# RWKV and attention block followed by a product-key expert layer

A Trainium2 kernel in Tile, and a series of changes to it. Each change is traced through the code, then its result is given.

`products` streams weight halves through `half()`, multiplies rounded and remainder parts on the tensor engine, and hands the r, k, v and q, k, v results to `rwkv` or `attn` generators in `live`, which are stepped between its yields. `output` projects their results in `mh` and `ml`, after which `queries` and `scores` score the keys. `hidden` then computes 128 blocks of expert activations, while `both_choices`, `tables` and `scatter` pick experts, build the gates in `gate_d` and send gated rows to `rows_d`. The last phase reads these rows back in blocks, gathers expert values and adds products into the eight PSUM groups `acc`; a runtime loop covers any extra blocks. Data dependencies on tiles order the engines, and a tagged tile waits until a slot of its tag is released by its readers.

## The inputs

The reference program's inputs, by name, type and shape:

~~~text
x: float32 [1, 256, 2048]
norm1_g: float32 [1, 2048]
w_in: float32 [1, 2048, 6592]
rwkv_mu: float32 [1, 3520]
rwkv_w0: float32 [1, 1024]
rwkv_w2: float32 [1, 96, 1024]
rwkv_a0: float32 [1, 1024]
rwkv_a2: float32 [1, 96, 1024]
rwkv_g2: float32 [1, 256, 1024]
rwkv_k_k: float32 [1, 1024]
rwkv_k_a: float32 [1, 1024]
rwkv_r_k: float32 [1, 16, 64]
rwkv_ln_g: float32 [1, 1024]
rwkv_ln_b: float32 [1, 1024]
w_out: float32 [1, 2048, 2048]
norm2_g: float32 [1, 2048]
peer_wq: float32 [1, 2048, 2048]
peer_sub_keys: float32 [1, 8, 2, 128, 128]
peer_u: float32 [1, 16384, 2048]
peer_v: float32 [1, 16384, 2048]
final_g: float32 [2048]
~~~

## The kernel

This version passes the check below. Parts that the changes do not touch are left out, as marked.

~~~python
import math
from contextlib import ExitStack
import numpy as np
import concourse.bass as bass
import concourse.tile as tile
from concourse import mybir
from concourse._compat import with_exitstack
F32 = mybir.dt.float32
F32R = mybir.dt.float32r
BF16 = mybir.dt.bfloat16
I32 = mybir.dt.int32
U32 = mybir.dt.uint32
AF = mybir.ActivationFunctionType
ALU = mybir.AluOpType
AX = mybir.AxisListType
PSUM = bass.MemoryType.PSUM
DRAM = bass.MemoryType.DRAM
P = 128
S = 256
D = 2048
KT = D // P
HK = KT // 2
AH = 8
RJ = 8
CH = 64
NC = S // CH
LOR = 96
EPS = 1e-6
GN_EPS = 64 * 1e-5
CDEC = math.exp(-0.5)
NKEY = 128
TOPK = 16
NEXP = NKEY * NKEY
BIG = -1e30
C_N1, C_N2, C_NF = 0, 16, 32
C_MR, C_MK, C_MV, C_MW, C_MA, C_MG = 48, 56, 64, 72, 73, 74
C_W0, C_A0, C_KK, C_KA, C_RK, C_LG, C_LB = 76, 84, 92, 100, 108, 116, 124
NCOL = 132
K_ID, K_BO, K_ONE = 0, 128, 256
K_MSK = 384
K_LV = K_MSK + 320
K_M1T = K_LV + 6 * 128
K_HM = K_M1T + 128
K_RS = K_HM + 128
K_AL = K_RS + NC * (CH + 1)
K_IO = K_AL + 512
K_E = K_IO + 128
K_SU = K_E + 128
NK = K_SU + 128
C0, C1, MID, DN = 28, 28, 52, 2
B1, BM = C0 * 128, (C0 + C1) * 128
BT = BM + 128 * 128
ROW = 257
# ... lines 54 to 82 left out
def col128(a):
    return np.asarray(a).reshape(-1, P).T
def blocks(w, width):
    n = w.shape[1] // width
    return np.ascontiguousarray(w.reshape(2, HK, P, n, width).transpose(3, 0, 2, 1, 4))
def pack(x, norm1_g, w_in, rwkv_mu, rwkv_w0, rwkv_w2, rwkv_a0, rwkv_a2, rwkv_g2,
         rwkv_k_k, rwkv_k_a, rwkv_r_k, rwkv_ln_g, rwkv_ln_b, w_out, norm2_g,
         peer_wq, peer_sub_keys, peer_u, peer_v, final_g):
    A = lambda a: np.asarray(a)
# ... lines 92 to 125 left out
_INS = ["x", "cols", "consts", "w_lora", "w_gate", "w_rkv", "w_qkv", "w2", "a2", "g2",
        "x_rows", "final_g", "w_out", "wq", "sk", "u", "v"]
@with_exitstack
def block_kernel(ctx: ExitStack, tc: tile.TileContext, x, cols, consts, w_lora, w_gate, w_rkv, w_qkv,
# ... lines 130 to 132 left out
    T = S
    BW = 8 * S
    SYNC = mybir.DependencyInfo(mybir.DependencyClass.Sync, mybir.DependencyReason.DATA)
    cp = ctx.enter_context(tc.tile_pool(name="cp", bufs=1))
    dp = ctx.enter_context(tc.tile_pool(name="dp", bufs=1, space=DRAM))
    raws = ctx.enter_context(tc.tile_pool(name="raws", bufs=3))
    spl = ctx.enter_context(tc.tile_pool(name="spl", bufs=2))
    mp = ctx.enter_context(tc.tile_pool(name="mp", bufs=1))
    gate_d = dp.tile([P, KT, BW], F32, name="gate_d")
    rows_d = dp.tile([BT + NEXP, ROW], F32, name="rows_d")
    h_d = dp.tile([S, D], F32, name="h_d")
    def cc(base, j=0):
        return cs[:, base + j:base + j + 1]
    halves = []
    for i in range(2):
        halves += [(w_lora[m, i].rearrange("p k c -> p (k c)"), HK * LOR) for m in range(2)]
    for w, n in ((w_gate, 2), (w_rkv, 3 * RJ), (w_qkv, 3 * AH)):
        halves += [(w[m, i].rearrange("p k c -> p (k c)"), HK * P) for m in range(n) for i in range(2)]
    KP = (4, 5, 6, 7, 0, 1, 2, 3)
    halves += [(w_out[m, i].rearrange("p k c -> p (k c)"), 1024) for m in range(4) for i in KP]
    if stage >= 3:
        halves += [(wq[m, i].rearrange("p k c -> p (k c)"), HK * P) for m in range(KT) for i in range(2)]
        halves += [(u[m, i].rearrange("p k c -> p (k c)"), HK * P) for m in range(NKEY) for i in range(2)]
        halves += [(v[:, m, i * 1024:(i + 1) * 1024], HK * P) for m in range(NKEY - DN, NKEY) for i in range(2)]
    state = {"next": 0, "ready": [], "pools": [spl]}
    def prefetch():
        if state["next"] >= len(halves):
            return
        src, n = halves[state["next"]]
        state["next"] += 1
        raw = raws.tile([P, HK * P], F32, tag="raw", name="raw")
        nc.sync.dma_start(raw[:, :n], src)
# ... lines 165 to 167 left out
        else:
            hi = pool.tile([P, HK * P], F32R, tag="whi", name="whi")
            lo = pool.tile([P, HK * P], F32R, tag="wlo", name="wlo")
        nc.scalar.activation(hi[:, :n], raw[:, :n], AF.Copy)
        state["dve"] = nc.vector.tensor_tensor(lo[:, :n], raw[:, :n], hi[:, :n].bitcast(F32), op=ALU.subtract)
        state["ready"].append((hi, lo))
    def half():
        while len(state["ready"]) < 2 and state["next"] < len(halves):
            prefetch()
        return state["ready"].pop(0)
    def gemm_half(ps, width, xh, xl, kts, first, last):
        hi, lo = half()
        for k, kt in enumerate(kts):
            a, b = hi[:, k * width:(k + 1) * width], lo[:, k * width:(k + 1) * width]
            nc.tensor.matmul(ps, a, xh(kt), start=first and k == 0, stop=False)
            nc.tensor.matmul(ps, a, xl(kt), start=False, stop=False)
            state["mm"] = nc.tensor.matmul(ps, b, xh(kt), start=False, stop=last and k == HK - 1)
            if k % 4 == 3:
                yield
    def together(pss, width, xh, xl):
        for i in range(2):
            for ps in pss:
                yield from gemm_half(ps, width, xh, xl, range(i * HK, (i + 1) * HK), i == 0, i == 1)
    def gemm(ps, width, xh, xl):
        for i in range(2):
            yield from gemm_half(ps, width, xh, xl, range(i * HK, (i + 1) * HK), i == 0, i == 1)
    def gemm_wide(ps, xk):
        for i in range(2):
            hi, lo = half()
            for k in range(HK):
                x_ = xk(i * HK + k)
                nc.tensor.matmul(ps.rearrange("p z t -> p (z t)"), hi[:, k * P:(k + 1) * P],
                                 x_.rearrange("p z t -> p (z t)"), start=i + k == 0, stop=False, skip_group_check=True)
                state["mm"] = nc.tensor.matmul(ps[:, 0, :], lo[:, k * P:(k + 1) * P], x_[:, 0, :], start=False,
                                               stop=i == 1 and k == HK - 1, skip_group_check=True)
                if k % 4 == 3:
                    yield
    def split(hi, lo, src):
        nc.scalar.activation(hi, src, AF.Copy)
        nc.vector.tensor_tensor(lo, src, hi.bitcast(F32), op=ALU.subtract)
    def split_scaled(hi, lo, src, col):
        nc.scalar.activation(hi, src, AF.Copy, scale=col)
        nc.vector.scalar_tensor_tensor(lo, src, col, hi.bitcast(F32), op0=ALU.mult, op1=ALU.subtract)
    TW = NC * (CH + 1)
    XB = 2
    RING = {"x": 4, "e": 12, "n": 6, "r": 3, "k": 3, "v": 3, "y": 2, "b": 2}
    def tmp(name, ring="e"):
        return w1.tile([P, TW], F32, tag="t" + ring, bufs=RING[ring], name=name)
    eps_t = cp.tile([P, 1], F32, name="eps_t")
    nc.vector.memset(eps_t, EPS)
    warm1 = cp.tile([P, 1], F32, name="warm1")
    nc.scalar.activation(warm1, eps_t, AF.Sqrt)
    cs = cp.tile([P, NCOL], F32, name="cs")
    nc.sync.dma_start(cs, cols)
    xT = mp.tile([P, KT, S], F32, tag="mh", name="xT")
    ml = mp.tile([P, KT, S], F32R, tag="ml", name="ml")
# ... lines 224 to 229 left out
    kb = cp.tile([P, 384], F32, name="kb")
    ident, bones, ones = kb[:, 0:128], kb[:, 128:256], kb[:, 256:384]
    xps = ExitStack()
    xp = xps.enter_context(tc.tile_pool(name="xp", bufs=1))
    ph1 = ExitStack()
    p1 = ph1.enter_context(tc.tile_pool(name="p1", bufs=1))
    w1 = ph1.enter_context(tc.tile_pool(name="w1", bufs=1))
    pps = ExitStack()
    pp = pps.enter_context(tc.tile_pool(name="pp", bufs=1, space=PSUM))
    BANKS = {"gm": 2, "mm": 1, "pw": 1, "px": 1, "pc": 1, "ch": 2}
    def bank(tag, shape=None):
        return pp.tile(shape or [P, S], F32, tag=tag, bufs=BANKS[tag], name="ps_" + tag)
    xh = xp.tile([P, KT, S], F32R, tag="xh", name="xh")
    xl = xp.tile([P, KT, S], F32R, tag="xl", name="xl")
    xhk, xlk = (lambda kt: xh[:, kt, :]), (lambda kt: xl[:, kt, :])
    rstd1 = p1.tile([P, S], F32, name="rstd1")
    for kt in range(KT):
        split_scaled(xh[:, kt, :], xl[:, kt, :], xT[:, kt, :], cc(C_N1, kt))
    def spread(dst, sums, make):
        ps = bank("mm")
        for t in range(2):
            r_ = make([P, 2])
            nc.vector.tensor_reduce(r_[:, 0:1], sums[t], axis=AX.X, op=ALU.add)
            nc.scalar.activation(r_[:, 0:1], r_[:, 0:1], AF.Sqrt, scale=1.0 / D, bias=eps_t)
            nc.vector.reciprocal(r_[:, 1:2], r_[:, 0:1])
            dg = make([P, P])
            nc.vector.tensor_scalar(dg, ident, r_[:, 1:2], None, op0=ALU.mult)
            yield
            nc.tensor.matmul(ps[:, t * P:(t + 1) * P], ones, dg, start=(t == 0), stop=(t == 1), skip_group_check=True)
        nc.scalar.activation(dst, ps, AF.Copy)
# ... lines 260 to 264 left out
    def first_norm():
        ps = bank("mm")
        with tc.issue_after(state["mm"].ins):
            nc.tensor.matmul(ps, ones, rstd1, start=True, stop=True)
        sd1 = tmp("sd1", "x")[:, :S]
        nc.scalar.activation(sd1, ps, AF.Sqrt, scale=1.0 / D, bias=eps_t)
        nc.vector.reciprocal(rstd1, sd1)
    mh = mp.tile([P, KT, S], F32R, tag="mh", name="mh")
    kr = p1.tile([P, NK - 384], F32, name="kr")
    def kc(base, n):
        return kr[:, base - 384:base - 384 + n]
    bo64 = p1.tile([P, P], F32, name="bo64")
    gneps = p1.tile([P, 1], F32, name="gneps")
    nc.vector.memset(gneps, GN_EPS)
    lor = p1.tile([P, 4, S], F32, name="lor")
    zt = p1.tile([P, ROW], F32, name="zt")
    nc.gpsimd.memset(zt, 0.0)
    wms = [p1.tile([P, NC, P], F32, name=f"wm{i}") for i in range(1, 6)]
    for w in wms:
        nc.gpsimd.memset(w, 0.0)
    W = lambda name, shape, bufs=1: w1.tile(shape, F32, tag=name, bufs=bufs, name=name)
    def c4(t):
        return t.rearrange("p (c t) -> p c t", c=NC)
# ... lines 288 to 292 left out
    idb = ident.unsqueeze(1).to_broadcast([P, NC, 128])
    def bd(dst, src):
        nc.gpsimd.tensor_tensor(dst.rearrange("p c (h t) -> p c h t", h=2),
                                src.unsqueeze(2).to_broadcast([P, NC, 2, CH]), hm4, op=ALU.mult)
    def mixed(ps, width, mucol, dst):
        ext = tmp("ext", "x")[:, :S + 1]
        nc.gpsimd.memset(ext[:width, 0:1], 0.0)
        nc.vector.tensor_tensor(ext[:width, 1:], ps[:width], rstd1[:width], op=ALU.mult)
        df = tmp("df", "x")[:, :S]
        nc.gpsimd.tensor_tensor(df[:width], ext[:width, :S], ext[:width, 1:], op=ALU.subtract)
        nc.vector.scalar_tensor_tensor(dst, df[:width], mucol[:width], ext[:width, 1:], op0=ALU.mult, op1=ALU.add)
    def rwkv(j, r, k, vv):
# ... lines 305 to 383 left out
        M = W("M", [P, NC, 320], 2)
# ... lines 385 to 395 left out
        XT = W("XT", [P, NC, 128], 2)
# ... lines 397 to 408 left out
        for i in range(1, 6):
# ... lines 410 to 415 left out
            X = W("X", [P, NC, 128], XB)
# ... lines 417 to 430 left out
        Z = None
        for c in range(NC):
# ... lines 433 to 451 left out
            if c < NC - 1:
# ... lines 453 to 463 left out
                Z = Zn
# ... lines 465 to 498 left out
    def attn(h, qkv):
        scale = P ** -0.5
        slope = 2.0 ** (-(h + 1.0))
        while tokens["m"] < 1:
            yield
        tokens["m"] -= 1
        R = W("M", [P, NC, 320], 2).rearrange("p a b -> p (a b)")
        pT = R[:, 0:512].rearrange("p (a q) -> p a q", a=2)
        vt = R[:, 512:768].rearrange("p (a b) -> p a b", a=2)
        z, e = R[:, 768:1024], R[:, 1024:1280]
        pv = bank("pc", [P, 2, P])
        for i in range(2):
            nc.tensor.transpose(pv[:, i, :], qkv[2][:, i * P:(i + 1) * P], ident)
        nc.scalar.activation(vt, pv, AF.Copy)
        yield
        for t in range(2):
            n = (t + 1) * P
            ps = bank("ch")
            nc.tensor.matmul(ps[:, :n], qkv[0][:, t * P:(t + 1) * P], qkv[1][:, :n], start=True, stop=True)
            nc.vector.scalar_tensor_tensor(z[:, :n], kc(K_AL + t * S, n), slope / scale, ps[:, :n],
                                           op0=ALU.mult, op1=ALU.add)
            mx = W("mx", [P, 1], 3)
            nc.vector.tensor_reduce(mx, z[:, :n], axis=AX.X, op=ALU.max)
            nm = W("nm", [P, 1], 3)
            nc.vector.tensor_scalar(nm, mx, -scale, None, op0=ALU.mult)
            sm = W("sm", [P, 1], 3)
            nc.scalar.activation(e[:, :n], z[:, :n], AF.Exp, scale=scale, bias=nm, accum_out=sm)
            yield
            ri = W("ari", [P, 1], 3)
            nc.vector.reciprocal(ri, sm)
            nc.vector.tensor_scalar(e[:, :n], e[:, :n], ri, None, op0=ALU.mult)
            yield
            pe = bank("pc", [P, 2, P])
            for i in range(t + 1):
                nc.tensor.transpose(pe[:, i, :], e[:, i * P:(i + 1) * P], ident)
            nc.scalar.activation(pT[:, 0:t + 1, t * P:(t + 1) * P], pe[:, 0:t + 1, :], AF.Copy)
        yield
        po = bank("mm")
        nc.tensor.matmul(po, vt[:, 0, :], pT[:, 0, :], start=True, stop=False)
        nc.tensor.matmul(po[:, P:], vt[:, 1, :], pT[:, 1, P:], start=False, stop=True)
        split(mh[:, h, :], ml[:, h, :], po)
        if "at" in dbg:
            at = tmp("at", "n")[:, :S]
            nc.scalar.activation(at, po, AF.Copy)
            nc.sync.dma_start(dbg["at"][:, h, :], at)
        tokens["m"] += 1
        yield
# ... lines 546 to 549 left out
    def clear(n):
        for _ in range(n):
            i = len(zero)
            if i < BT // P // 8:
                zero.append(nc.sync.dma_start(gv[:, 8 * i:8 * i + 8, :], zt.unsqueeze(1).to_broadcast([P, 8, ROW])))
    def products():
# ... lines 556 to 561 left out
        nc.vector.tensor_scalar(bo64, bones, 1.0 / 64, None, op0=ALU.mult)
        psg = [bank("ch", [P, S]) for _ in range(2)]
        yield from gemm(psg[0], P, xhk, xlk)
        for n, _ in enumerate(gemm(psg[1], P, xhk, xlk)):
            if n == 1:
                first_norm()
# ... lines 568 to 570 left out
            yield
        mixed(psg[1], P, cc(C_MG, 1), lor[:, 3, :])
        state["pools"] = [spl, spl, spare[0]]
        for j in range(RJ):
            while len(live) > 4:
                step_all()
            got = []
            for i, mu in enumerate((C_MR, C_MK, C_MV)):
                ps = bank("gm")
                yield from gemm(ps, P, xhk, xlk)
                dst = tmp("rkv"[i], "rkv"[i])[:, :S]
                mixed(ps, P, cc(mu, j), dst)
                if j == 0 and i == 0:
                    nc.scalar.activation(lor[:, 2:4, :], lor[:, 2:4, :], AF.Sigmoid)
                    nc.scalar.activation(lor[:LOR, 0, :], lor[:LOR, 0, :], AF.Tanh)
                got.append(dst)
            live.append(rwkv(j, *got))
            clear(2)
        state["pools"] = [spl]
        for h in range(AH):
            while len(live) > 4:
                step_all()
            got = []
            for i in range(3):
                ps = bank("gm")
                yield from gemm(ps, P, xhk, xlk)
                dst = tmp("qkv"[i] + "a", "rkv"[i])[:, :S]
                nc.vector.tensor_tensor(dst, ps, rstd1, op=ALU.mult)
                got.append(dst)
            live.append(attn(h, got))
            clear(1)
    def step_all(most=4):
        for g in list(live[:most]):
            if next(g, 0) == 0:
                live.remove(g)
    def deal(main):
        for _ in main:
            step_all()
    deal(products())
    def output():
        for m in range(4):
            pss = [bank("gm" if m % 2 == 0 else ("pw", "px")[t], [P, 512]) for t in range(2)]
            for n, kp in enumerate(KP):
                if m == 0 and n == 4:
                    yield "attention"
                hi, lo = half()
# ... lines 617 to 641 left out
    ap_ = ctx.enter_context(tc.tile_pool(name="ap", bufs=16))
    spl3 = ctx.enter_context(tc.tile_pool(name="spl3", bufs=1))
    state["pools"] = [spl, spl, spl3]
    sps = ExitStack()
    sp = sps.enter_context(tc.tile_pool(name="sp", bufs=1))
    def big(name, dt=F32, shape=None):
        t = ap_.tile([P, BW], dt, tag="A", name=name)
        if shape is None:
            return t
        n = shape[0] * shape[1]
        return t[:, :n].rearrange("p (a b) -> p a b", a=shape[0])
    def chunked(name, n, width, dt=F32):
        per = BW // width
        tiles = [big(f"{name}{i}", dt, (min(per, n - i * per), width)) for i in range(-(-n // per))]
        return lambda k: tiles[k // per][:, k % per, :]
    def small(name, dt=F32):
        return sp.tile([P, S], dt, tag="s", bufs=4, name=name)
# ... lines 659 to 664 left out
    ssq = sp.tile([P, 2, 4], F32, name="ssq")
    def turned(m):
        for kk in range(4 * m, 4 * m + 4):
            ps = bank("mm")
            for t in range(2):
                nc.tensor.transpose(ps[:, t * P:(t + 1) * P], ht[t][:, kk * P:(kk + 1) * P], ident)
            nc.scalar.activation(hg(kk), ps, AF.Copy, scale=cc(C_N2, kk))
            split(yhk(kk), ylk(kk), hg(kk))
            yield
# ... lines 674 to 686 left out
    if "h" in dbg:
        for t in range(2):
            nc.sync.dma_start(dbg["h"][t], ht[t])
    if stage < 3:
        sps.close()
        pps.close()
        return
    rstd2 = sp.tile([P, S], F32, name="rstd2")
    live.append(spread(rstd2, [ssq[:, t, :] for t in range(2)], lambda sh: small("sp2")[:, :sh[1]]))
    iota = sp.tile([P, P], F32, name="iota")
    nc.sync.dma_start(iota, consts[:, K_IO:K_IO + P])
    nx = [mp.tile([P, HK, 2, S], F32R, tag=tag, name="nx") for tag in ("mh", "ml")]
    nk = lambda kt: nx[kt // HK][:, kt % HK]
    sck = [chunked(f"sc{t}", 16, NKEY) for t in range(2)]
    def scores(b, ps):
        skb = sp.tile([P, NKEY], F32, tag="skb", bufs=2, name="skb")
        nc.gpsimd.dma_start(skb, sk[:, b, :])
        qt = small("qt")
        nc.vector.tensor_tensor(qt, ps, rstd2, op=ALU.mult)
        xn = small("xn")
        nc.vector.tensor_tensor(xn, hg(b), rstd2, op=ALU.mult)
        split(nk(b)[:, 0, :], nk(b)[:, 1, :], xn)
        yield
        ps = bank("pc", [P, 2, NKEY])
        for t in range(2):
            nc.tensor.matmul(ps[:, t, :], qt[:, t * P:(t + 1) * P], skb, start=(t == 0),
                             stop=(t == 1), skip_group_check=True)
        for t in range(2):
            nc.scalar.activation(sck[t](b), ps[:, t, :], AF.Copy)
        scored["n"] = b + 1
        yield
    def top16(vals, idx, src, scratch):
        nc.vector.max(out=vals[:, 0:8], in_=src)
        nc.vector.max_index(out=idx[:, 0:8], in_max=vals[:, 0:8], in_values=src)
        nc.vector.match_replace(out=scratch, in_to_replace=vals[:, 0:8], in_values=src, imm_value=-3.0e38)
        nc.vector.max(out=vals[:, 8:16], in_=scratch)
        nc.vector.max_index(out=idx[:, 8:16], in_max=vals[:, 8:16], in_values=scratch)
# ... lines 724 to 728 left out
    def firsts():
        for b in range(16):
            for t in (1, 0):
                while scored["n"] <= b:
                    yield 0
                scr = small("scr")
                top16(sv_of(t)[:, b, :], si_of(t)[:, b, :], sck[t](b), scr[:, :NKEY])
                yield 1.6
    scored, finding = {"n": 0}, firsts()
    def queries():
        for b in range(16):
            ps = bank("gm")
            yield from gemm(ps, P, yhk, ylk)
            live.append(scores(b, ps))
    credit = 0.0
    for _ in queries():
        step_all()
        credit = min(credit + 0.3, 2.0)
        if credit > 0:
            credit -= next(finding, 0)
    while live:
        step_all()
    def choose(t):
        tk, sv, si = tks[t], sv_of(t), si_of(t)
        sif = tk[:, 512:768].rearrange("p (a k) -> p a k", a=16)
        m = lambda i: tk[:, 768 + i * P:768 + (i + 1) * P].rearrange("p (h k) -> p h k", h=8)
        best, bi, e, kx, kf = m(0), m(1).bitcast(U32), m(2), m(3).bitcast(U32), m(4)
        pk = big("pick")
        pick, tr = (pk[:, 384 * i:384 * i + 384].rearrange("p (a b) -> p a b", a=3) for i in range(2))
        m3 = lambda i: pick[:, i, :].rearrange("p (h k) -> p h k", h=8)
        nc.vector.tensor_copy(sif, si)
        sv4 = sv.rearrange("p (h z) k -> p h z k", z=2)
        sif4 = sif.rearrange("p (h z) k -> p h z k", z=2)
        oh = big("oh")[:, 0:1024].rearrange("p (h s k) -> p h s k", h=4, s=16)
        for h in range(0, 8, 4):
            nc.vector.tensor_tensor(oh, sv4[:, h:h + 4, 0, :].unsqueeze(3).to_broadcast(b4),
                                    sv4[:, h:h + 4, 1, :].unsqueeze(2).to_broadcast(b4), op=ALU.add)
            yield 1.2
            for q in range(4):
                scr = small("scr")
                top16(best[:, h + q, :], bi[:, h + q, :], oh[:, q].rearrange("p a b -> p (a b)"), scr)
                yield 2.2
        nc.vector.tensor_tensor(e, best, best[:, :, 0:1].to_broadcast([P, 8, 16]), op=ALU.subtract)
        nc.scalar.activation(e, e, AF.Exp)
        sm = sp.tile([P, 8, 1], F32, tag="sm", bufs=2, name="sm")
        yield 0.3
        nc.vector.tensor_reduce(sm, e, axis=AX.X, op=ALU.add)
        nc.vector.reciprocal(sm, sm)
        nc.vector.tensor_tensor(m3(2), e, sm.to_broadcast([P, 8, 16]), op=ALU.mult)
        yield 0.7
        for z in (1, 0):
            if z == 0:
                nc.vector.tensor_scalar(kx, bi, 4, None, op0=ALU.logical_shift_right)
            else:
                nc.vector.tensor_scalar(kx, bi, 15, None, op0=ALU.bitwise_and)
            nc.vector.tensor_copy(kf, kx)
            for h in range(0, 8, 4):
                hs = slice(h, h + 4)
                nc.vector.tensor_tensor(oh, kf[:, hs].unsqueeze(3).to_broadcast(b4),
                                        iota[:, 0:16].unsqueeze(1).unsqueeze(1).to_broadcast(b4), op=ALU.is_equal)
                yield 1.2
                nc.vector.tensor_tensor(oh, oh, sif4[:, hs, z, :].unsqueeze(2).to_broadcast(b4), op=ALU.mult)
                yield 1.2
                nc.vector.tensor_reduce(m3(z)[:, hs], oh, axis=AX.X, op=ALU.add)
                yield 1.2
        pt = bank("mm", [P, 3, P])
        for i in range(3):
            nc.tensor.transpose(pt[:, i, :], pick[:, i, :], ident)
        yield 0.3
        nc.scalar.activation(tr, pt, AF.Copy)
        chosen[t] = tr
        yield 0.1
    NB = 4
    act = [sp.tile([P, P], F32, name=f"act{t}") for t in range(2)]
    def table(t):
        while t not in chosen:
            yield 0
        tr = chosen[t]
        b3 = [P, NB, P]
        col = lambda i, n: tr[:, i, n:n + NB].unsqueeze(2).to_broadcast(b3)
        row = iota.unsqueeze(1).to_broadcast(b3)
        made = {}
        def marks(n):
            ob = big("ob")
            o1, o2, og = (ob[:, i * NB * P:(i + 1) * NB * P].rearrange("p (n k) -> p n k", n=NB) for i in range(3))
            nc.vector.tensor_tensor(o2, row, col(1, n), op=ALU.is_equal)
            yield 0.78
            nc.vector.tensor_tensor(o1, row, col(0, n), op=ALU.is_equal)
            made[n] = o1, o2, og
            yield 0.78
        def weighted(n, i):
            _, o2, og = made[n]
            nc.scalar.activation(og[:, i, :], o2[:, i, :], AF.Copy, scale=tr[:, 2, n + i:n + i + 1])
        def sums(q, gc):
            nc.sync.dma_start(gate_d[:, t * 8 + q, :], gc.rearrange("p a t b -> p (a t b)"))
            w = big("mt")[:, 0:1024].rearrange("p (a t b) -> p a t b", t=8, b=8)
            nc.gpsimd.tensor_tensor(w, gc[:, :, 0:8], gc[:, :, 8:16], op=ALU.add)
            for k in (4, 2):
                nc.gpsimd.tensor_tensor(w[:, :, 0:k], w[:, :, 0:k], w[:, :, k:2 * k], op=ALU.add)
            a_ = act[t].rearrange("p (a b) -> p a b", b=8)
            if q:
                nc.gpsimd.tensor_tensor(w[:, :, 0], w[:, :, 0], w[:, :, 1], op=ALU.add)
                nc.gpsimd.tensor_tensor(a_, a_, w[:, :, 0], op=ALU.add)
            else:
                nc.gpsimd.tensor_tensor(a_, w[:, :, 0], w[:, :, 1], op=ALU.add)
        gcs, late = {}, []
        def product(n):
            o1, _, og = made.pop(n)
            ps = bank(("pw", "px")[n // NB % 2], [P, NB, P])
            for i in range(NB):
                nc.tensor.matmul(ps[:, i, :], o1[:, i, :], og[:, i, :], start=True, stop=True, skip_group_check=True)
                if i % 2:
                    yield 0.02
            late.append((ps, n))
        def taken():
            ps, n = late.pop(0)
            q, k = n // 16, n % 16
            if q not in gcs:
                gcs[q] = big(f"gc{q % 2}").rearrange("p (a t b) -> p a t b", t=16, b=8)
            nc.scalar.activation(gcs[q][:, :, k:k + NB].rearrange("p a t b -> p t a b"),
                                 ps.rearrange("p t (a b) -> p t a b", b=8), AF.Copy)
            if k == 16 - NB:
                sums(q, gcs.pop(q))
        for n in range(0, P + 2 * NB, NB):
            if n < P:
                yield from marks(n)
            if NB <= n <= P:
                for i in range(NB):
                    weighted(n - NB, i)
                yield 0.02
            if late:
                taken()
                yield 0.02
            if 2 * NB <= n:
                yield from product(n - 2 * NB)
        while late:
            taken()
            yield 0.02
        chosen[t, "table"] = True
    place = cp.tile([P, P], I32, name="place")
    eint = sp.tile([P, P], I32, name="eint")
    nblk = cp.tile([P, 1], I32, name="nblk")
    def places():
        while not ((0, "table") in chosen and (1, "table") in chosen):
            yield 0
        V = nc.vector
        wk, we = big("wk"), big("we")
        nc.sync.dma_start(we[:, 0:256], consts[:, K_E:K_E + 256])
        enum, upper = we[:, 0:128], we[:, 128:256]
        f = lambda i: wk[:, i * P:(i + 1) * P]
        m = [f(0), f(1)]
        alone, sums, rank, inside = [f(2), f(3)], [f(4), f(5), f(6)], [f(7), f(8), f(9)], [f(10), f(11)]
        both, mid, pos, tmp_ = f(12), f(13), f(14), f(15)
        tot = sp.tile([P, 4], F32, name="tot")
        off = sp.tile([P, 4], F32, name="off")
        for t in range(2):
            V.tensor_scalar(m[t], act[t], 0.0, None, op0=ALU.is_gt)
            V.memset(m[t][:, NKEY - DN:], 0.0)
        V.tensor_tensor(both, m[0], m[1], op=ALU.mult)
        yield 0.8
        for t in range(2):
            V.tensor_tensor(alone[t], m[t], both, op=ALU.subtract)
            V.tensor_tensor_scan(sums[t], ones, alone[t], 0.0, op0=ALU.mult, op1=ALU.add)
            V.tensor_copy(tot[:, t:t + 1], sums[t][:, P - 1:P])
            yield 0.9
        def ranks(cols):
            a, n = cols
            ps = bank("pc", [P, 2, 4])
            nc.tensor.matmul(ps[:, 0, 0:n], upper, tot[:, a:a + n], start=True, stop=True, skip_group_check=True)
            nc.tensor.matmul(ps[:, 1, 0:n], ones, tot[:, a:a + n], start=True, stop=True, skip_group_check=True)
            return ps
        ps = ranks((0, 2))
        yield 0.3
        V.tensor_copy(off[:, 0:2], ps[:, 0, 0:2])
        V.tensor_tensor(mid, m[0], m[1], op=ALU.max)
        V.scalar_tensor_tensor(pos, mid, -1.0, enum, op0=ALU.mult, op1=ALU.mult)
        V.scalar_tensor_tensor(tmp_, mid, -float(BT), pos, op0=ALU.mult, op1=ALU.add)
        V.scalar_tensor_tensor(pos, enum, float(BT), tmp_, op0=ALU.add, op1=ALU.add)
        yield 1.2
        for t, n, base in ((0, C0, 0), (1, C1, B1)):
            V.scalar_tensor_tensor(rank[t], sums[t], off[:, t:t + 1], alone[t], op0=ALU.add, op1=ALU.subtract)
            V.scalar_tensor_tensor(inside[t], rank[t], float(n * P), alone[t], op0=ALU.is_lt, op1=ALU.mult)
            V.tensor_tensor(mid, mid, inside[t], op=ALU.subtract)
            V.scalar_tensor_tensor(tmp_, rank[t], float(base), inside[t], op0=ALU.add, op1=ALU.mult)
            V.tensor_tensor(pos, pos, tmp_, op=ALU.add)
            yield 1.5
        V.tensor_tensor_scan(sums[2], ones, mid, 0.0, op0=ALU.mult, op1=ALU.add)
        V.tensor_copy(tot[:, 2:3], sums[2][:, P - 1:P])
        ps = ranks((2, 1))
        yield 0.5
        V.tensor_copy(off[:, 2:4], ps[:, :, 0])
        V.scalar_tensor_tensor(rank[2], sums[2], off[:, 2:3], mid, op0=ALU.add, op1=ALU.subtract)
        V.scalar_tensor_tensor(tmp_, rank[2], float(BM), mid, op0=ALU.add, op1=ALU.mult)
        V.tensor_tensor(pos, pos, tmp_, op=ALU.add)
        V.tensor_copy(place, pos)
        V.tensor_scalar(off[:, 3:4], off[:, 3:4], 127.0, None, op0=ALU.add)
        V.tensor_copy(nblk, off[:, 3:4])
        V.tensor_scalar(nblk, nblk, 7, None, op0=ALU.logical_shift_right)
        V.tensor_copy(eint, enum)
        chosen["places"] = True
        yield 2
    As, gts, done = [], {}, []
    hid = {"n": 0}
    def gates_of(g):
        if g not in gts and g < NKEY // 8:
            gts[g] = big(f"gt{g % 2}").rearrange("p (q t) -> p q t", q=KT)
            nc.gpsimd.dma_start(gts[g], gate_d[:, :, g * P:(g + 1) * P])
        return gts.get(g)
    rows = {}
    def gated(i2, eng=nc.gpsimd):
        if i2 % 7 == 0:
            rows[0] = big("at")
            n = min(7, NKEY - i2)
            eng.tensor_copy(rows[0][:, 0:n * ROW].rearrange("p (n c) -> p n c", c=ROW)[:, :, T].bitcast(I32),
                                  eint[:, i2:i2 + n])
        g = gates_of(i2 // 8)
        if i2 % 8 == 1:
            gates_of(i2 // 8 + 1)
            gts.pop(i2 // 8 - 1, None)
        at = rows[0][:, i2 % 7 * ROW:(i2 % 7 + 1) * ROW]
        k = i2 % 8
        eng.tensor_tensor(at[:, 0:T].rearrange("p (q t) -> p q t", q=KT),
                          As[i2 // 8][:, k, :].rearrange("p (q t) -> p q t", q=KT),
                          g.rearrange("p q (t b) -> p q t b", b=8)[:, :, :, k], op=ALU.mult)
        return at
    def scatter():
        while "places" not in chosen:
            yield 0
        gates_of(0)
        yield 0
        for i2 in range(NKEY - DN):
            while hid["n"] <= i2:
                yield 0
            at = gated(i2)
            s_ = nc.gpsimd.indirect_dma_start(
                out=rows_d, out_offset=bass.IndirectOffsetOnAxis(ap=place[:, i2:i2 + 1], axis=0),
                in_=at, in_offset=None)
            for z_ in done:
                tc.declare_no_dep(s_.ins, z_.ins, reason="other rows")
            for z_ in zero:
                tc.add_manual_dep(s_.ins, z_.ins.name, SYNC, reason="zeros first")
            done.append(s_)
            yield 1.5
    summed = []
    def gelu():
        part, dst, i2 = summed.pop()
        state["gelu"] = nc.scalar.activation(dst, part, AF.Gelu)
        hid["n"] = i2 + 1
    def hidden():
        for i2 in range(NKEY):
            if i2 % 8 == 0:
                As.append(big(f"A{i2 // 8}").rearrange("p (e t) -> p e t", e=8))
            ps = bank("gm", [P, 2, S])
            wide = gemm_wide(ps, nk)
            next(wide)
            if summed:
                gelu()
            yield
            yield from wide
            part = small("part")
            nc.scalar.activation(part, ps[:, 1, :], AF.Copy)
            nc.vector.tensor_tensor(part, part, ps[:, 0, :], op=ALU.add)
            summed.append((part, As[-1][:, i2 % 8, :], i2))
        gelu()
    def both_choices():
        yield from finding
        for t in (1, 0):
            yield from choose(t)
    def tables():
        for t in (1, 0):
            yield from table(t)
        yield from places()
    STEP = 1.44
    beside = [[both_choices(), 0.55, 0.0], [tables(), 0.38, 0.0], [scatter(), 1.0, 0.0]]
    def run(b, most=None):
        while b[2] > 0 and (most is None or most > 0):
            c = next(b[0], None)
            if c is None:
                b[1], b[2] = 0, 0
                return
            b[2] -= c
            if c == 0:
                b[2] = min(b[2], 0)
                return
    for n, _ in enumerate(hidden()):
        for b in beside:
            b[2] = min(b[2] + STEP * b[1], 2 * STEP)
# ... lines 1016 to 1025 left out
    vp = ctx.enter_context(tc.tile_pool(name="vp", bufs=1))
    def halves_of(at):
        ah = vp.tile([P, T], F32R, tag="ah", bufs=3, name="ah")
        al_ = vp.tile([P, T], F32R, tag="al_", bufs=3, name="al_")
        split(ah, al_, at)
        return ah, al_
    def products_of(t, q, ah, al_, vh, vl, first, end):
        ps, ts_ = acc[t * 4 + q], slice(t * P, (t + 1) * P)
        nc.tensor.matmul(ps, ah[:, ts_], vh, start=first, stop=False, skip_group_check=True)
        nc.tensor.matmul(ps, ah[:, ts_], vl, start=False, stop=False, skip_group_check=True)
        nc.tensor.matmul(ps, al_[:, ts_], vh, start=False, stop=end, skip_group_check=True)
    def rows_at(row, k=0):
        if k % 7 == 0:
            rows[1] = big("ag")
        ag = rows[1][:, k % 7 * ROW:(k % 7 + 1) * ROW]
        rd = nc.sync.dma_start(ag, rows_d[row:row + P, :] if isinstance(row, int) else rows_d[bass.ds(row, P), :])
        return ag, rd
    def gather(ag):
        raw = big("vraw")
        nc.gpsimd.indirect_dma_start(out=raw, out_offset=None, in_=vf,
                                     in_offset=bass.IndirectOffsetOnAxis(ap=ag[:, T:ROW].bitcast(I32), axis=0))
        return raw
    def divided(ag, raw):
        ah, al_ = halves_of(ag[:, 0:T])
        hi, lo = big("vhi", F32R), big("vlo", F32R)
        split(hi, lo, raw)
        return ah, al_, hi, lo
    def block(tiles, ah, al_, hi, lo, end):
        for t in tiles:
            for q in range(4):
                sl = slice(q * 512, (q + 1) * 512)
                products_of(t, q, ah, al_, hi[:, sl], lo[:, sl], False, end)
    for i2 in range(NKEY - DN, NKEY):
        with tc.issue_after(state["gelu"].ins), tc.issue_after(u_end.ins):
            ah, al_ = halves_of(gated(i2, nc.vector)[:, 0:T])
        for i in range(2):
            hi, lo = half()
            for t in range(2):
                for q in range(2):
                    sl = slice(q * 512, (q + 1) * 512)
                    products_of(t, i * 2 + q, ah, al_, hi[:, sl], lo[:, sl], i2 == NKEY - DN, False)
    order = []
    for i in range(max(C0, C1, -(-MID // 2))):
        for n, row, tiles in ((2 * i, BM, (0, 1)), (i, 0, (0,)), (2 * i + 1, BM, (0, 1))):
            if n < {BM: MID, 0: C0}[row]:
                order.append((row + n * P, tiles))
        if i >= 4:
            order.append((B1 + (i - 4) * P, (1,))) if i - 4 < C1 else None
# ... lines 1074 to 1077 left out
    for k in range(len(order) + 5):
        if k < len(order):
            ag, rd = rows_at(order[k][0], k)
            if k < 6:
                for s_ in done:
                    tc.add_manual_dep(rd.ins, s_.ins.name, SYNC, reason="rows")
            read.append(ag)
        if 1 <= k <= len(order):
            raws_.append(gather(read[k - 1]))
        if 3 <= k < len(order) + 3:
            cut.append(divided(read[k - 3], raws_[k - 3]))
        if k == 12:
            warm = vp.tile([P, 1], F32, name="warm")
            nc.scalar.activation(warm, eps_t, AF.Sqrt)
        if k >= 5:
            j = k - 5
            for t in order[j][1]:
                block((t,), *cut[j], ends[t] == j)
    count = nc.values_load(nblk[0:1, 0:1], min_val=0, max_val=128,
                           skip_runtime_bounds_check_because="a count of at most 16384 experts in blocks of 128")
    with tc.For_i(MID, count, 1) as i:
        ag, _ = rows_at(i * P + BM)
        block((0, 1), *divided(ag, gather(ag)), True)
    gf = mp.tile([P, D], F32, tag="ml", name="gf")
    nc.gpsimd.dma_start(gf, final_g.rearrange("(o d) -> o d", o=1).to_broadcast([P, D]))
    yr = mp.tile([P, 2, D], F32, tag="mh", name="yr")
    nc.sync.dma_start(yr, h_d.rearrange("(t p) d -> p t d", p=P))
    ss3 = vp.tile([P, 2, 4], F32, name="ss3")
    zs = [big(f"z{t}") for t in range(2)]
    def last(t):
        r3 = vp.tile([P, 2], F32, tag="r3", bufs=2, name="r3")
        nc.vector.tensor_reduce(r3[:, 0:1], ss3[:, t, :], axis=AX.X, op=ALU.add)
        nc.scalar.activation(r3[:, 0:1], r3[:, 0:1], AF.Sqrt, scale=1.0 / D, bias=eps_t)
        nc.vector.reciprocal(r3[:, 1:2], r3[:, 0:1])
        for m in (0, 2, 1, 3):
            sl = slice(m * 512, (m + 1) * 512)
            if m < 2:
                nc.scalar.activation(yr[:, t, sl], zs[t][:, sl], AF.Copy, scale=r3[:, 1:2])
            else:
                nc.vector.tensor_scalar(yr[:, t, sl], zs[t][:, sl], r3[:, 1:2], None, op0=ALU.mult)
            nc.sync.dma_start(out[t * P:(t + 1) * P, sl], yr[:, t, sl])
    def times_g(t, m, eng):
        sl = slice(m * 512, (m + 1) * 512)
        eng.tensor_tensor(zs[t][:, sl], yr[:, t, sl], gf[:, sl], op=ALU.mult)
# ... lines 1122 to 1132 left out
def kernel(**inputs):
# ... lines 1134 to 1139 left out
    for name in _INS:
        a = packed[name]
        arrays[f"in_{name}_dram"] = a
        args.append(nc.dram_tensor(f"in_{name}_dram", a.shape, mybir.dt.from_np(a.dtype), kind="ExternalInput").ap())
    out = nc.dram_tensor("out_0_dram", (S, D), F32, kind="ExternalOutput").ap()
# ... lines 1145 to 1150 left out
~~~

## The check

Each version is built for the chip and then run in the instruction-level simulator with its race detector on. The run must end, and the outputs must be finite and agree with the reference within bounds. A version can fail by a data race (a PSUM bank conflict among them), a semaphore race, a deadlock, NaN or inf, wrong values, a read of memory that it has not written, or a refusal by the build. The simulator fills memory that was never written with NaN and refuses most reads of bytes that still belong to an earlier tile. Tile gives a tile its slot at its first write; tiles of one tag take their slots in the order in which the code first writes them, while other ready work may be reordered; a deadlock over slots is found when the kernel is built.

## Change 1, to the kernel above

~~~diff
--- before.py
+++ after.py
@@ -191,17 +191,6 @@
     def gemm(ps, width, xh, xl):
         for i in range(2):
             yield from gemm_half(ps, width, xh, xl, range(i * HK, (i + 1) * HK), i == 0, i == 1)
-    def gemm_wide(ps, xk):
-        for i in range(2):
-            hi, lo = half()
-            for k in range(HK):
-                x_ = xk(i * HK + k)
-                nc.tensor.matmul(ps.rearrange("p z t -> p (z t)"), hi[:, k * P:(k + 1) * P],
-                                 x_.rearrange("p z t -> p (z t)"), start=i + k == 0, stop=False, skip_group_check=True)
-                state["mm"] = nc.tensor.matmul(ps[:, 0, :], lo[:, k * P:(k + 1) * P], x_[:, 0, :], start=False,
-                                               stop=i == 1 and k == HK - 1, skip_group_check=True)
-                if k % 4 == 3:
-                    yield
     def split(hi, lo, src):
         nc.scalar.activation(hi, src, AF.Copy)
         nc.vector.tensor_tensor(lo, src, hi.bitcast(F32), op=ALU.subtract)
@@ -695,8 +684,9 @@
     live.append(spread(rstd2, [ssq[:, t, :] for t in range(2)], lambda sh: small("sp2")[:, :sh[1]]))
     iota = sp.tile([P, P], F32, name="iota")
     nc.sync.dma_start(iota, consts[:, K_IO:K_IO + P])
-    nx = [mp.tile([P, HK, 2, S], F32R, tag=tag, name="nx") for tag in ("mh", "ml")]
-    nk = lambda kt: nx[kt // HK][:, kt % HK]
+    nh = mp.tile([P, KT, S], F32R, tag="mh", name="nh")
+    nl = mp.tile([P, KT, S], F32R, tag="ml", name="nl")
+    nhk, nlk = (lambda kt: nh[:, kt, 0:T]), (lambda kt: nl[:, kt, 0:T])
     sck = [chunked(f"sc{t}", 16, NKEY) for t in range(2)]
     def scores(b, ps):
         skb = sp.tile([P, NKEY], F32, tag="skb", bufs=2, name="skb")
@@ -705,7 +695,7 @@
         nc.vector.tensor_tensor(qt, ps, rstd2, op=ALU.mult)
         xn = small("xn")
         nc.vector.tensor_tensor(xn, hg(b), rstd2, op=ALU.mult)
-        split(nk(b)[:, 0, :], nk(b)[:, 1, :], xn)
+        split(nh[:, b, :], nl[:, b, :], xn)
         yield
         ps = bank("pc", [P, 2, NKEY])
         for t in range(2):
@@ -754,7 +744,7 @@
         m = lambda i: tk[:, 768 + i * P:768 + (i + 1) * P].rearrange("p (h k) -> p h k", h=8)
         best, bi, e, kx, kf = m(0), m(1).bitcast(U32), m(2), m(3).bitcast(U32), m(4)
         pk = big("pick")
-        pick, tr = (pk[:, 384 * i:384 * i + 384].rearrange("p (a b) -> p a b", a=3) for i in range(2))
+        pick, tr = (pk[:, 512 * i:512 * i + 512].rearrange("p (a b) -> p a b", a=4) for i in range(2))
         m3 = lambda i: pick[:, i, :].rearrange("p (h k) -> p h k", h=8)
         nc.vector.tensor_copy(sif, si)
         sv4 = sv.rearrange("p (h z) k -> p h z k", z=2)
@@ -774,8 +764,12 @@
         yield 0.3
         nc.vector.tensor_reduce(sm, e, axis=AX.X, op=ALU.add)
         nc.vector.reciprocal(sm, sm)
-        nc.vector.tensor_tensor(m3(2), e, sm.to_broadcast([P, 8, 16]), op=ALU.mult)
+        nc.vector.tensor_tensor(e, e, sm.to_broadcast([P, 8, 16]), op=ALU.mult)
+        gh = sp.tile([P, P], F32R, name="gh")
+        nc.scalar.activation(gh, e.rearrange("p h k -> p (h k)"), AF.Copy)
+        nc.scalar.activation(pick[:, 2, :], gh.bitcast(F32), AF.Copy)
         yield 0.7
+        nc.vector.tensor_tensor(m3(3), e, m3(2), op=ALU.subtract)
         for z in (1, 0):
             if z == 0:
                 nc.vector.tensor_scalar(kx, bi, 4, None, op0=ALU.logical_shift_right)
@@ -791,8 +785,8 @@
                 yield 1.2
                 nc.vector.tensor_reduce(m3(z)[:, hs], oh, axis=AX.X, op=ALU.add)
                 yield 1.2
-        pt = bank("mm", [P, 3, P])
-        for i in range(3):
+        pt = bank("mm", [P, 4, P])
+        for i in range(4):
             nc.tensor.transpose(pt[:, i, :], pick[:, i, :], ident)
         yield 0.3
         nc.scalar.activation(tr, pt, AF.Copy)
@@ -960,6 +954,7 @@
             while hid["n"] <= i2:
                 yield 0
             at = gated(i2)
+            nc.vector.tensor_copy(at[:, T:ROW].bitcast(I32), eint[:, i2:i2 + 1])
             s_ = nc.gpsimd.indirect_dma_start(
                 out=rows_d, out_offset=bass.IndirectOffsetOnAxis(ap=place[:, i2:i2 + 1], axis=0),
                 in_=at, in_offset=None)
@@ -968,28 +963,15 @@
             for z_ in zero:
                 tc.add_manual_dep(s_.ins, z_.ins.name, SYNC, reason="zeros first")
             done.append(s_)
-            yield 1.5
-    summed = []
-    def gelu():
-        part, dst, i2 = summed.pop()
-        state["gelu"] = nc.scalar.activation(dst, part, AF.Gelu)
-        hid["n"] = i2 + 1
+            yield 2.35
     def hidden():
         for i2 in range(NKEY):
             if i2 % 8 == 0:
                 As.append(big(f"A{i2 // 8}").rearrange("p (e t) -> p e t", e=8))
-            ps = bank("gm", [P, 2, S])
-            wide = gemm_wide(ps, nk)
-            next(wide)
-            if summed:
-                gelu()
-            yield
-            yield from wide
-            part = small("part")
-            nc.scalar.activation(part, ps[:, 1, :], AF.Copy)
-            nc.vector.tensor_tensor(part, part, ps[:, 0, :], op=ALU.add)
-            summed.append((part, As[-1][:, i2 % 8, :], i2))
-        gelu()
+            ps = bank("gm")
+            yield from gemm(ps[:, :T], P, nhk, nlk)
+            state["gelu"] = nc.scalar.activation(As[-1][:, i2 % 8, 0:T], ps[:, :T], AF.Gelu)
+            hid["n"] = i2 + 1
     def both_choices():
         yield from finding
         for t in (1, 0):
@@ -999,7 +981,7 @@
             yield from table(t)
         yield from places()
     STEP = 1.44
-    beside = [[both_choices(), 0.55, 0.0], [tables(), 0.38, 0.0], [scatter(), 1.0, 0.0]]
+    beside = [[both_choices(), 0.55, 0.0], [tables(), 0.45, 0.0], [scatter(), 1.0, 0.0]]
     def run(b, most=None):
         while b[2] > 0 and (most is None or most > 0):
             c = next(b[0], None)
@@ -1057,7 +1039,7 @@
                 products_of(t, q, ah, al_, hi[:, sl], lo[:, sl], False, end)
     for i2 in range(NKEY - DN, NKEY):
         with tc.issue_after(state["gelu"].ins), tc.issue_after(u_end.ins):
-            ah, al_ = halves_of(gated(i2, nc.vector)[:, 0:T])
+            ah, al_ = halves_of(gated(i2)[:, 0:T])
         for i in range(2):
             hi, lo = half()
             for t in range(2):
~~~

The change replaces `gemm_wide` with three-product `gemm` calls over separate `nh` and `nl`, calls Gelu straight from PSUM, and gives `pick` a rounded gate plane and a remainder plane. Two things are to be checked: whether the planes of `tr` that `table` reads carry the gates accurately enough for the bounds, and whether `hid["n"]` advances only after the `As` slice that `scatter` reads has its Gelu traced.

`gh` is an F32R tile that receives `e` through `AF.Copy`, so it holds each gate rounded. `pick[:, 2, :]` takes those bits back as F32, `m3(3)` takes `e` minus them, and four transposes fill `pt`, 4 x 128 columns. In `table`, `col(0, n)` and `col(1, n)` read the index planes, whole numbers below 128, and `weighted` reads plane 2; plane 3 has no reader. The gates lose their remainder, but the loss is relative to each gate: even a significand of eight bits would move one by under half a percent. Which experts are chosen rests on planes 0 and 1. The bounds hold.

In `hidden` a tile is appended at `i2 % 8 == 0`, so `As[-1]` is `As[i2 // 8]`. The Gelu writes `As[-1][:, i2 % 8, 0:T]` with `T` = 256, the whole slice, and only the next line sets `hid["n"] = i2 + 1`. `scatter` spins on `while hid["n"] <= i2:`, so `gated(i2)` is traced after that Gelu, and the read-after-write on the tile orders the engines.

Verdict: it passes the check.

Result: the version passed the check.

## Change 2, to the kernel above

This one passes the check and is taken as given; some later changes start from it.

~~~diff
--- before.py
+++ after.py
@@ -146,8 +146,11 @@
     halves = []
     for i in range(2):
         halves += [(w_lora[m, i].rearrange("p k c -> p (k c)"), HK * LOR) for m in range(2)]
-    for w, n in ((w_gate, 2), (w_rkv, 3 * RJ), (w_qkv, 3 * AH)):
-        halves += [(w[m, i].rearrange("p k c -> p (k c)"), HK * P) for m in range(n) for i in range(2)]
+    ORDER = [("r", 0), ("r", 1)] + [x for j in range(2, RJ) for x in (("r", j), ("a", j - 2))] + [("a", AH - 2), ("a", AH - 1)]
+    blocks_ = [(w_gate, m) for m in range(2)]
+    for what, n in ORDER:
+        blocks_ += [((w_rkv if what == "r" else w_qkv), 3 * n + i) for i in range(3)]
+    halves += [(w[m, i].rearrange("p k c -> p (k c)"), HK * P) for w, m in blocks_ for i in range(2)]
     KP = (4, 5, 6, 7, 0, 1, 2, 3)
     halves += [(w_out[m, i].rearrange("p k c -> p (k c)"), 1024) for m in range(4) for i in KP]
     if stage >= 3:
@@ -571,9 +574,7 @@
             yield
         mixed(psg[1], P, cc(C_MG, 1), lor[:, 3, :])
         state["pools"] = [spl, spl, spare[0]]
-        for j in range(RJ):
-            while len(live) > 4:
-                step_all()
+        def pair(j):
             got = []
             for i, mu in enumerate((C_MR, C_MK, C_MV)):
                 ps = bank("gm")
@@ -586,10 +587,7 @@
                 got.append(dst)
             live.append(rwkv(j, *got))
             clear(2)
-        state["pools"] = [spl]
-        for h in range(AH):
-            while len(live) > 4:
-                step_all()
+        def head(h):
             got = []
             for i in range(3):
                 ps = bank("gm")
@@ -599,6 +597,12 @@
                 got.append(dst)
             live.append(attn(h, got))
             clear(1)
+        for k, (what, n) in enumerate(ORDER):
+            while len(live) > 4:
+                step_all()
+            if what == "a":
+                state["pools"] = [spl]
+            yield from (pair if what == "r" else head)(n)
     def step_all(most=4):
         for g in list(live[:most]):
             if next(g, 0) == 0:
@@ -911,7 +915,7 @@
             V.tensor_tensor(mid, mid, inside[t], op=ALU.subtract)
             V.scalar_tensor_tensor(tmp_, rank[t], float(base), inside[t], op0=ALU.add, op1=ALU.mult)
             V.tensor_tensor(pos, pos, tmp_, op=ALU.add)
-            yield 1.5
+            yield 2.6
         V.tensor_tensor_scan(sums[2], ones, mid, 0.0, op0=ALU.mult, op1=ALU.add)
         V.tensor_copy(tot[:, 2:3], sums[2][:, P - 1:P])
         ps = ranks((2, 1))
~~~

## Change 3, on top of change 2

~~~diff
--- before.py
+++ after.py
@@ -805,7 +805,7 @@
     NB = 4
     act = [sp.tile([P, P], F32, name=f"act{t}") for t in range(2)]
     def table(t):
-        while t not in chosen:
+        while 0 not in chosen or 1 not in chosen:
             yield 0
         tr = chosen[t]
         b3 = [P, NB, P]
@@ -943,7 +943,7 @@
         if i2 % 7 == 0:
             rows[0] = big("at")
             n = min(7, NKEY - i2)
-            eng.tensor_copy(rows[0][:, 0:n * ROW].rearrange("p (n c) -> p n c", c=ROW)[:, :, T].bitcast(I32),
+            nc.gpsimd.tensor_copy(rows[0][:, 0:n * ROW].rearrange("p (n c) -> p n c", c=ROW)[:, :, T].bitcast(I32),
                                   eint[:, i2:i2 + n])
         g = gates_of(i2 // 8)
         if i2 % 8 == 1:
@@ -963,7 +963,7 @@
         for i2 in range(NKEY - DN):
             while hid["n"] <= i2:
                 yield 0
-            at = gated(i2)
+            at = gated(i2, nc.gpsimd if i2 % 2 else nc.vector)
             s_ = nc.gpsimd.indirect_dma_start(
                 out=rows_d, out_offset=bass.IndirectOffsetOnAxis(ap=place[:, i2:i2 + 1], axis=0),
                 in_=at, in_offset=None)
@@ -972,7 +972,7 @@
             for z_ in zero:
                 tc.add_manual_dep(s_.ins, z_.ins.name, SYNC, reason="zeros first")
             done.append(s_)
-            yield 1.5
+            yield 2.3
     summed = []
     def gelu():
         part, dst, i2 = summed.pop()
@@ -1003,7 +1003,7 @@
             yield from table(t)
         yield from places()
     STEP = 1.44
-    beside = [[both_choices(), 0.55, 0.0], [tables(), 0.38, 0.0], [scatter(), 1.0, 0.0]]
+    beside = [[both_choices(), 0.6, 0.0], [tables(), 0.45, 0.0], [scatter(), 1.0, 0.0]]
     def run(b, most=None):
         while b[2] > 0 and (most is None or most > 0):
             c = next(b[0], None)
@@ -1093,15 +1093,18 @@
         if k == 12:
             warm = vp.tile([P, 1], F32, name="warm")
             nc.scalar.activation(warm, eps_t, AF.Sqrt)
+        if k == 40:
+            count = nc.values_load(nblk[0:1, 0:1], min_val=0, max_val=128,
+                                   skip_runtime_bounds_check_because="a count of at most 16384 experts in blocks of 128")
+            with tc.For_i(MID, count, 1) as i:
+                rows[2] = rows[1]
+                ag, _ = rows_at(i * P + BM)
+                rows[1] = rows[2]
+                block((0, 1), *divided(ag, gather(ag)), False)
         if k >= 5:
             j = k - 5
             for t in order[j][1]:
                 block((t,), *cut[j], ends[t] == j)
-    count = nc.values_load(nblk[0:1, 0:1], min_val=0, max_val=128,
-                           skip_runtime_bounds_check_because="a count of at most 16384 experts in blocks of 128")
-    with tc.For_i(MID, count, 1) as i:
-        ag, _ = rows_at(i * P + BM)
-        block((0, 1), *divided(ag, gather(ag)), True)
     gf = mp.tile([P, D], F32, tag="ml", name="gf")
     nc.gpsimd.dma_start(gf, final_g.rearrange("(o d) -> o d", o=1).to_broadcast([P, D]))
     yr = mp.tile([P, 2, D], F32, tag="mh", name="yr")
~~~

The change makes `table` wait for both choices, alternates `gated` between engines with the id copy on `nc.gpsimd`, and moves the `For_i` over extra blocks to `k == 40`, ahead of that step's `block`. Two things are to be checked: whether the `acc` groups stay open until `ends[t]`, and whether the `ah` and `al_` slots that `divided` needs inside the loop are released by readers traced before it.

`products_of` opens each of the eight `acc` groups once, with `first` true only at `i2 == NKEY - DN`. The loop passes `False` as `end`, and a closing flag comes only from `ends[t] == j` in the step's own `block`. The loop adds into open groups, so this place holds.

At step 40, `cut.append(divided(read[k - 3], raws_[k - 3]))` has filled `cut[37]`, while the last `block` traced, at step 39, took `j` = 34. `cut[35]`, `cut[36]` and `cut[37]` therefore own all 3 slots of `ah`, and their readers are traced after the loop.

`divided` inside the loop asks for a fourth `ah`, the first tile that `split` writes. It waits for the slot of `cut[35]`, which is freed by `block` for `j` = 35. `order[35]` is the fourth entry of `i` = 9, for tile 1, so that `block` adds into `acc[4]` to `acc[7]`. The loop's `block((0, 1), ...)` adds there too and is traced first, so `j` = 35 waits for the whole loop. The loop waits for the slot, and the circle is closed.

Verdict: it deadlocks.

Result: the version deadlocked.

~~~text
DeadlockException: Deadlock detected!
Tile ah_17647 (needed by I-17629, BassTileLoopBlock from kernel.py::1099) is waiting for a slot of tag 'ah' (without tag= or offset=, a tile's tag is its name) of pool 'vp' (bufs=3); all of that tag's slots are held by ah_17552, ah_17577, ah_17614.
If the tiles on a line above must be live at the same time, raise bufs= for their tag or give some of them another tag.
  line 1152, in kernel: with _tile.TileContext(nc) as tc:
~~~

## Change 4, on top of change 1

~~~diff
--- before.py
+++ after.py
@@ -803,63 +803,60 @@
         row = iota.unsqueeze(1).to_broadcast(b3)
         made = {}
         def marks(n):
-            ob = big("ob")
-            o1, o2, og = (ob[:, i * NB * P:(i + 1) * NB * P].rearrange("p (n k) -> p n k", n=NB) for i in range(3))
+            ob = big("ob", F32R)
+            o1, o2 = (ob[:, i * NB * P:(i + 1) * NB * P].rearrange("p (n k) -> p n k", n=NB) for i in range(2))
+            og = ob[:, 2 * NB * P:].rearrange("p (n z k) -> p n z k", n=NB, z=2)
             nc.vector.tensor_tensor(o2, row, col(1, n), op=ALU.is_equal)
-            yield 0.78
             nc.vector.tensor_tensor(o1, row, col(0, n), op=ALU.is_equal)
-            made[n] = o1, o2, og
-            yield 0.78
-        def weighted(n, i):
-            _, o2, og = made[n]
-            nc.scalar.activation(og[:, i, :], o2[:, i, :], AF.Copy, scale=tr[:, 2, n + i:n + i + 1])
-        def sums(q, gc):
-            nc.sync.dma_start(gate_d[:, t * 8 + q, :], gc.rearrange("p a t b -> p (a t b)"))
-            w = big("mt")[:, 0:1024].rearrange("p (a t b) -> p a t b", t=8, b=8)
+            made[n] = o1, o2.bitcast(F32), og
+        def weighted(n):
+            o1, o2, og = made[n]
+            nc.gpsimd.tensor_tensor(og[:, :, 0, :], o2, col(2, n), op=ALU.mult)
+            for i in range(NB):
+                nc.scalar.activation(og[:, i, 1, :], o2[:, i, :], AF.Copy, scale=tr[:, 3, n + i:n + i + 1])
+        marks(0)
+        yield 0.1
+        for q in range(8):
+            gc = big(f"gc{q % 2}").rearrange("p (e t) -> p e t", t=16)
+            late = []
+            for n in range(q * 16, q * 16 + 16, NB):
+                if n + NB < P:
+                    marks(n + NB)
+                weighted(n)
+                yield 1.4
+                o1, _, og = made.pop(n)
+                for i in range(0, NB, 2):
+                    ps = bank(("ch", "pw", "ch", "px")[(n // 2 + i // 2) % 4], [P, 2, 2, P])
+                    for j in range(2):
+                        nc.tensor.matmul(ps[:, j].rearrange("p a b -> p (a b)"), o1[:, i + j, :],
+                                         og[:, i + j].rearrange("p a b -> p (a b)"), start=True, stop=True,
+                                         skip_group_check=True)
+                    late.append((ps, n + i - q * 16))
+                    yield 0
+                    if len(late) > 1:
+                        ps_, k = late.pop(0)
+                        evict(gc, ps_, k)
+                        yield 0.45
+            while late:
+                evict(gc, *late.pop(0))
+                yield 0.45
+            nc.sync.dma_start(gate_d[:, t * 8 + q, :], gc.rearrange("p e t -> p (e t)"))
+            w = big("mt")[:, 0:1024].rearrange("p (e t) -> p e t", t=8)
             nc.gpsimd.tensor_tensor(w, gc[:, :, 0:8], gc[:, :, 8:16], op=ALU.add)
             for k in (4, 2):
                 nc.gpsimd.tensor_tensor(w[:, :, 0:k], w[:, :, 0:k], w[:, :, k:2 * k], op=ALU.add)
-            a_ = act[t].rearrange("p (a b) -> p a b", b=8)
             if q:
-                nc.gpsimd.tensor_tensor(w[:, :, 0], w[:, :, 0], w[:, :, 1], op=ALU.add)
-                nc.gpsimd.tensor_tensor(a_, a_, w[:, :, 0], op=ALU.add)
+                nc.gpsimd.tensor_tensor(w[:, :, 0:1], w[:, :, 0:1], w[:, :, 1:2], op=ALU.add)
+                nc.gpsimd.tensor_tensor(act[t], act[t], w[:, :, 0], op=ALU.add)
             else:
-                nc.gpsimd.tensor_tensor(a_, w[:, :, 0], w[:, :, 1], op=ALU.add)
-        gcs, late = {}, []
-        def product(n):
-            o1, _, og = made.pop(n)
-            ps = bank(("pw", "px")[n // NB % 2], [P, NB, P])
-            for i in range(NB):
-                nc.tensor.matmul(ps[:, i, :], o1[:, i, :], og[:, i, :], start=True, stop=True, skip_group_check=True)
-                if i % 2:
-                    yield 0.02
-            late.append((ps, n))
-        def taken():
-            ps, n = late.pop(0)
-            q, k = n // 16, n % 16
-            if q not in gcs:
-                gcs[q] = big(f"gc{q % 2}").rearrange("p (a t b) -> p a t b", t=16, b=8)
-            nc.scalar.activation(gcs[q][:, :, k:k + NB].rearrange("p a t b -> p t a b"),
-                                 ps.rearrange("p t (a b) -> p t a b", b=8), AF.Copy)
-            if k == 16 - NB:
-                sums(q, gcs.pop(q))
-        for n in range(0, P + 2 * NB, NB):
-            if n < P:
-                yield from marks(n)
-            if NB <= n <= P:
-                for i in range(NB):
-                    weighted(n - NB, i)
-                yield 0.02
-            if late:
-                taken()
-                yield 0.02
-            if 2 * NB <= n:
-                yield from product(n - 2 * NB)
-        while late:
-            taken()
-            yield 0.02
+                nc.gpsimd.tensor_tensor(act[t], w[:, :, 0], w[:, :, 1], op=ALU.add)
+            yield 0.1
         chosen[t, "table"] = True
-    place = cp.tile([P, P], I32, name="place")
+    def evict(gc, ps, k):
+        g = gc[:, :, k:k + 2].rearrange("p e t -> p t e")
+        nc.scalar.activation(g, ps[:, :, 1, :], AF.Copy)
+        nc.vector.tensor_tensor(g, g, ps[:, :, 0, :], op=ALU.add)
+    place = sp.tile([P, P], I32, name="place")
     eint = sp.tile([P, P], I32, name="eint")
     nblk = cp.tile([P, 1], I32, name="nblk")
     def places():
~~~

The change rewrites `table` to multiply F32R marks by high and low gate planes, stores `gc` as `(e t)`, sums the planes in `evict`, and moves `place` to `sp`. Two things are to be checked: whether `gated` indexes the `gate_d` data in the order in which `table` stores it, and whether each `ps` in `late` is evicted before its `ch`, `pw` or `px` bank is written again.

`table` now views `gc` as `"p (e t) -> p e t"` with `t=16` and stores it so, which puts key `e` and token `t` at column 16e + t of `gate_d`. `gates_of(g)` loads 128 of these columns, eight keys of 16 tokens, so key `k` of the group lies at 16k + t. `gated` still reads `g.rearrange("p q (t b) -> p q t b", b=8)[:, :, :, k]`, which is column 8t + k. The two agree only where 15k = 7t, at k = t = 0 and at k = 7, t = 15: 2 of 128 positions. For k = 3, t = 5 it reads column 43, the gate of key 2 for token 11. `As` is multiplied by another key's or token's gate.

The banks hold. `ps` takes `ch`, `pw`, `ch`, `px` in turn, `late` never keeps more than two, and the older is evicted before the next `bank` call; `ch` has 2 slots. `act` is summed from `gc` with the new axes, so `place` is right. The rows reach their places with wrong gates, and the output has wrong values.

Verdict: it gives wrong values.

Result: the version gave wrong values.

~~~text
output 0 (1, 256, 2048): relative error 1.052e+00 (under 2e-2 is asked for); farthest at (0, 1, 1333): 54.90139389038086 for -72.68707275390625
~~~

## Change 5, on top of change 2

This one passes the check and is taken as given; later changes start from it.

~~~diff
--- before.py
+++ after.py
@@ -805,7 +805,7 @@
     NB = 4
     act = [sp.tile([P, P], F32, name=f"act{t}") for t in range(2)]
     def table(t):
-        while t not in chosen:
+        while 0 not in chosen or 1 not in chosen:
             yield 0
         tr = chosen[t]
         b3 = [P, NB, P]
@@ -963,7 +963,7 @@
         for i2 in range(NKEY - DN):
             while hid["n"] <= i2:
                 yield 0
-            at = gated(i2)
+            at = gated(i2, nc.gpsimd if i2 % 2 else nc.vector)
             s_ = nc.gpsimd.indirect_dma_start(
                 out=rows_d, out_offset=bass.IndirectOffsetOnAxis(ap=place[:, i2:i2 + 1], axis=0),
                 in_=at, in_offset=None)
@@ -972,7 +972,7 @@
             for z_ in zero:
                 tc.add_manual_dep(s_.ins, z_.ins.name, SYNC, reason="zeros first")
             done.append(s_)
-            yield 1.5
+            yield 2.3
     summed = []
     def gelu():
         part, dst, i2 = summed.pop()
@@ -1003,7 +1003,7 @@
             yield from table(t)
         yield from places()
     STEP = 1.44
-    beside = [[both_choices(), 0.55, 0.0], [tables(), 0.38, 0.0], [scatter(), 1.0, 0.0]]
+    beside = [[both_choices(), 0.6, 0.0], [tables(), 0.45, 0.0], [scatter(), 1.0, 0.0]]
     def run(b, most=None):
         while b[2] > 0 and (most is None or most > 0):
             c = next(b[0], None)
@@ -1097,11 +1097,14 @@
             j = k - 5
             for t in order[j][1]:
                 block((t,), *cut[j], ends[t] == j)
-    count = nc.values_load(nblk[0:1, 0:1], min_val=0, max_val=128,
-                           skip_runtime_bounds_check_because="a count of at most 16384 experts in blocks of 128")
-    with tc.For_i(MID, count, 1) as i:
-        ag, _ = rows_at(i * P + BM)
-        block((0, 1), *divided(ag, gather(ag)), True)
+        if k == 40:
+            count = nc.values_load(nblk[0:1, 0:1], min_val=0, max_val=128,
+                                   skip_runtime_bounds_check_because="a count of at most 16384 experts in blocks of 128")
+            with tc.For_i(MID, count, 1) as i:
+                rows[2] = rows[1]
+                ag, _ = rows_at(i * P + BM)
+                rows[1] = rows[2]
+                block((0, 1), *divided(ag, gather(ag)), False)
     gf = mp.tile([P, D], F32, tag="ml", name="gf")
     nc.gpsimd.dma_start(gf, final_g.rearrange("(o d) -> o d", o=1).to_broadcast([P, D]))
     yr = mp.tile([P, 2, D], F32, tag="mh", name="yr")
~~~

## Change 6, on top of change 5

~~~diff
--- before.py
+++ after.py
@@ -943,7 +943,7 @@
         if i2 % 7 == 0:
             rows[0] = big("at")
             n = min(7, NKEY - i2)
-            eng.tensor_copy(rows[0][:, 0:n * ROW].rearrange("p (n c) -> p n c", c=ROW)[:, :, T].bitcast(I32),
+            nc.gpsimd.tensor_copy(rows[0][:, 0:n * ROW].rearrange("p (n c) -> p n c", c=ROW)[:, :, T].bitcast(I32),
                                   eint[:, i2:i2 + n])
         g = gates_of(i2 // 8)
         if i2 % 8 == 1:
@@ -1105,6 +1105,10 @@
                 ag, _ = rows_at(i * P + BM)
                 rows[1] = rows[2]
                 block((0, 1), *divided(ag, gather(ag)), False)
+        if k >= 5:
+            j = k - 5
+            for t in order[j][1]:
+                block((t,), *cut[j], ends[t] == j)
     gf = mp.tile([P, D], F32, tag="ml", name="gf")
     nc.gpsimd.dma_start(gf, final_g.rearrange("(o d) -> o d", o=1).to_broadcast([P, D]))
     yr = mp.tile([P, 2, D], F32, tag="mh", name="yr")
~~~

The change puts the id copy in `gated` on `nc.gpsimd` whatever `eng` is, and adds an `if k >= 5` step calling `block` after the `k == 40` part. Two things are to be checked: whether the ids copied from `eint` are in `at` before the indirect DMA that sends them, and whether each `cut[j]` is accumulated into `acc` exactly once per tile of `order[j]`.

`nc.gpsimd.tensor_copy` writes column `T` = 256 of up to seven records in `rows[0]`, and `eng.tensor_tensor` writes columns 0 to 255 of one record. The indirect DMA names `in_=at`, all 257 columns, and is traced after both, so it waits for both writers. The ids are in place.

`if k >= 5:` now stands before `if k == 40:` and again after it. Both take `j = k - 5`, so every `cut[j]` is added into `acc` twice and each expert row in it would count double. That fault needs a run to show; the build stops first, over slots.

At step 40 `divided` has filled `cut[37]`. `cut[35]` has been read once but is read again after the loop, so with `cut[36]` it makes three `ah` tiles in 3 slots. The loop's `divided` needs a fourth and waits for the slot of `cut[35]`. That slot waits for the second `block` of `j` = 35, which adds for tile 1 into `acc[4]` to `acc[7]`. The loop's `block((0, 1), ...)` adds there earlier in the trace, so that second `block` waits for the loop. Nothing can move.

Verdict: it deadlocks.

Result: the version deadlocked.

~~~text
DeadlockException: Deadlock detected!
Tile ah_18319 (needed by I-18301, BassTileLoopBlock from kernel.py::1103) is waiting for a slot of tag 'ah' (without tag= or offset=, a tile's tag is its name) of pool 'vp' (bufs=3); all of that tag's slots are held by ah_18176, ah_18213, ah_18274.
If the tiles on a line above must be live at the same time, raise bufs= for their tag or give some of them another tag.
  line 1156, in kernel: with _tile.TileContext(nc) as tc:
~~~
